# A change to a kernel

A Trainium2 kernel in raw Bass. Each change is traced through the code before it is run; then its result is given, and at the end why.

## The inputs

From the reference program:

~~~python
D_MODEL = 1024
BATCH = 1
SEQ = 512
DEPTH = 1
HEAD_DIM = 64
SB_HEADS = 8
SB_WIDTH = SB_HEADS * HEAD_DIM
RW_HEADS = 8
RW_WIDTH = RW_HEADS * HEAD_DIM
DECAY_LORA = 64
ICLR_LORA = 64
GATE_LORA = 160
N_BRANCHES = 2
SHIFT_WIDTH = 3 * RW_WIDTH + DECAY_LORA + ICLR_LORA + GATE_LORA
IN_COLS = 3 * SB_WIDTH + SHIFT_WIDTH + N_BRANCHES * D_MODEL
N_GROUPS = 4
EXPERTS_PER_GROUP = 8
N_EXPERTS = N_GROUPS * EXPERTS_PER_GROUP
TOP_K_IN_GROUP = 2
D_EXPERT = 512
Q_BLOCK = 128
NORM_EPS = 1e-6
GN_EPS = 64e-5
L2_EPS = 1e-12
kernel_name = 'hybrid_stickbreak_rwkv7_hmoe_block'
_drawn_inputs = setup_inputs
def setup_inputs(seed: int = 0) -> dict:
    key = jax.random.key(seed)
    ks = jax.random.split(key, 32)
    f32 = jnp.float32
    L = DEPTH
    def nrm(k, shape, scale):
        return jax.random.normal(k, shape, f32) * scale
    return {
        'x': nrm(ks[0], (BATCH, SEQ, D_MODEL), 1.0),
        'c': nrm(ks[1], (BATCH, D_MODEL), 1.0),
        'w_mod': nrm(ks[2], (L, D_MODEL, 6 * D_MODEL), 0.5 * D_MODEL ** -0.5),
        'b_mod': nrm(ks[3], (L, 6 * D_MODEL), 0.01),
        'norm_gains': 1.0 + nrm(ks[4], (L, 4, D_MODEL), 0.02),
        'w_in': nrm(ks[5], (L, D_MODEL, IN_COLS), D_MODEL ** -0.5),
        'gate_bias': nrm(ks[6], (L, N_BRANCHES * D_MODEL), 0.01),
        'shift_mu': jax.random.uniform(ks[7], (L, SHIFT_WIDTH), f32),
        'w0': nrm(ks[8], (L, RW_WIDTH), 0.5),
        'w_decay_up': nrm(ks[9], (L, DECAY_LORA, RW_WIDTH), 0.5 * DECAY_LORA ** -0.5),
        'a0': nrm(ks[10], (L, RW_WIDTH), 0.1),
        'w_iclr_up': nrm(ks[11], (L, ICLR_LORA, RW_WIDTH), ICLR_LORA ** -0.5),
        'w_gate_up': nrm(ks[12], (L, GATE_LORA, RW_WIDTH), GATE_LORA ** -0.5),
        'k_k': 0.85 + nrm(ks[13], (L, RW_WIDTH), 0.05),
        'k_a': 1.0 + nrm(ks[14], (L, RW_WIDTH), 0.05),
        'r_k': nrm(ks[15], (L, RW_HEADS, HEAD_DIM), 0.1),
        'lnx_w': 1.0 + nrm(ks[16], (L, RW_WIDTH), 0.02),
        'lnx_b': nrm(ks[17], (L, RW_WIDTH), 0.01),
        'w_o_sb': nrm(ks[18], (L, SB_WIDTH, D_MODEL), SB_WIDTH ** -0.5),
        'w_o_rw': nrm(ks[19], (L, RW_WIDTH, D_MODEL), RW_WIDTH ** -0.5),
        'w_out': nrm(ks[20], (L, D_MODEL, D_MODEL), D_MODEL ** -0.5),
        'w_group': nrm(ks[21], (L, D_MODEL, N_GROUPS), D_MODEL ** -0.5),
        'w_router': nrm(ks[22], (L, D_MODEL, N_EXPERTS), D_MODEL ** -0.5),
        'w_up1': nrm(ks[23], (L, N_EXPERTS, D_MODEL, D_EXPERT), D_MODEL ** -0.5),
        'w_up3': nrm(ks[24], (L, N_EXPERTS, D_MODEL, D_EXPERT), D_MODEL ** -0.5),
        'w_down': nrm(ks[25], (L, N_EXPERTS, D_EXPERT, D_MODEL), D_EXPERT ** -0.5),
    }
def setup_inputs(seed=0):
    import zlib
    import numpy as np
    out = dict(_drawn_inputs(seed))
    spreads = {}
    factors = {'gate_bias': 7.372, 'k_k': 4.407, 'lnx_w': 3.122, 'lnx_b': 8.0}
    for name, (base, spread) in spreads.items():
        noise = np.random.default_rng([zlib.crc32(name.encode()), seed]).standard_normal(out[name].shape)
        drawn = base * np.exp(spread * noise) if base else spread * noise
        out[name] = __import__('jax').numpy.asarray(drawn.astype(out[name].dtype))
    for name, factor in factors.items():
        out[name] = (out[name] * factor).astype(out[name].dtype)
    return out
~~~

## The kernel

This version passes the check below. Parts that the changes do not touch are left out, as marked.

~~~python
from contextlib import ExitStack
import numpy as np
import concourse.bass as bass
from concourse import mybir
F32 = mybir.dt.float32
F32R = mybir.dt.float32r
I32 = mybir.dt.int32
ALU = mybir.AluOpType
ACT = mybir.ActivationFunctionType
AX = mybir.AxisListType.X
P = 128
T = 512
# ... lines 13 to 16 left out
FT = W // P
HD = 64
NH = 8
C = 64
NCH = T // C
# ... lines 22 to 24 left out
CAP = 64
# ... lines 26 to 91 left out
def build(nc, x, c, w_mod, b_mod, gains, w_in, gate_bias, shift_mu, w0, w_decay_up, a0, w_iclr_up, w_gate_up,
# ... lines 93 to 95 left out
    with ctx:
        def sb(name, shape, dt=F32):
# ... lines 98 to 105 left out
        with (nc.sbuf_tensor("results", [P, D], F32R) as yo, nc.sbuf_tensor("key_rows", [P, 2, T], F32) as key_rows,
# ... lines 107 to 136 left out
        with nc.sbuf_tensor("under_back", [P, 12 * 2048 + 512], F32), nc.sbuf_tensor("back", [P, NSET, T], F32R) as back:
# ... lines 138 to 152 left out
        idx_i = sb("idx_i", [P, MAXB], I32)
        idx_now = sb("idx_now", [P, NSET], I32)
        nblk_i = sb("nblk_i", [1, 24], I32)
        ps = ctx.enter_context(nc.psum_tensor("ps", [P, 8, 512], F32))
        psf = ps[:, :, :].rearrange("p b n -> p (b n)")
        def K(name):
            a, w = CONST[name]
            return cst[:, a:a + w]
# ... lines 161 to 167 left out
        eps_rms, eps_gn, one, nowhere = (K("eps")[:, i:i + 1] for i in range(4))
# ... lines 169 to 175 left out
        s_MT, s_X, s_XT, s_Mak, s_Mrb, s_Mrk, s_W = 10, 11, 12, 14, 3, 7, 6
        s_H, s_y, s_y2 = 6, 10, 12
# ... lines 178 to 182 left out
        tok = {i: arena[:, i, :].rearrange("p (c f d) -> p c f d", c=NCH, f=FT) for i in (s_Vt, s_Bt, s_Kt, s_H)}
        chk = {i: arena[:, i, :].rearrange("p (f c t) -> p f c t", f=FT, c=NCH)
               for i in (s_MT, s_X, s_XT, s_Mak, s_Mrb, s_Mrk, s_W, s_B, s_Kd)}
# ... lines 186 to 219 left out
        sil, hid, hidT = (S(13, 1)[:, 256 * i:256 * i + 256] for i in range(3))
        acc = x1
        x1_stored, x1_rows = ([S(i)[:, D * h:D * h + D] for i in (0, 1, 15, 16)] for h in range(2))
        route2 = ST[:, :, :].rearrange("p b n -> p (b n)")
# ... lines 224 to 229 stand in the diff
            return a.rearrange("p (j q k) -> p j q k", j=2, k=KD // 2)
        def in_row_order(a):
            return a.rearrange("p (j q k) -> p q j k", j=2, k=KD // 2)
        def row_order(a):
# ... lines 234 to 238 left out
        def up_pair(u, k):
# ... lines 240 to 242 left out
            first, step = ((8, 2), (0, 15))[u - 1]
            return arena[:, first + q:first + q + step + 1:step, o:o + 512]
# ... lines 245 to 279 left out
        gram_done, gram_evac, invw_done, invw_evac, invx_done, invx_evac, invt_done, invt_evac = (sem(n) for n in (
            "gram_done", "gram_evac", "invw_done", "invw_evac", "invx_done", "invx_evac", "invt_done", "invt_evac"))
        hp_done, hp_evac, zc_done, zc_evac, sa_done, sa_evac, st_done, st_evac, yc_done, yc_evac = (sem(n) for n in (
            "hp_done", "hp_evac", "zc_done", "zc_evac", "sa_done", "sa_evac", "st_done", "st_evac", "yc_done", "yc_evac"))
# ... lines 284 to 320 left out
        HP_BANK = (0, 1, 6, 7)
# ... lines 322 to 328 left out
        EARLY = (0, 2, 1, 3)
# ... lines 330 to 341 left out
        before = {}
# ... lines 343 to 368 left out
        def ring_place(n):
            if slot_of[n] >= 5:
                return S({5: 6, 6: 11}[slot_of[n]], 2)
            at = {3: 4096, 4: 4096 + 2048}.get(slot_of[n], 4096 * slot_of[n])
# ... lines 373 to 421 left out
        def _(sp):
            sp.wait_ge(params_in, 16 * N_SMALL)
            for n, (name, src, width, sl) in enumerate(chunk_table):
# ... lines 425 to 449 left out
                sp.dma_start(ring_place(n).rearrange("p (k n) -> p k n", k=src.shape[1]), src).then_inc(ring_in[sl], 16)
# ... lines 451 to 521 left out
        def _(pool):
# ... lines 523 to 564 left out
            def output_weight_lower(half, k):
                pool.wait_ge(w_rounded, W_ROUNDED + KD * half + k + 1)
                nc.gpsimd.tensor_tensor(wo_lo[half][k], chunk(("WO1", "WO0")[half], KD)[:, k, :], wo_hi[half][k].bitcast(F32), ALU.subtract).then_inc(w_split, 1)
# ... lines 568 to 610 left out
        def _(act):
            links = [0]
            def link(ins):
                links[0] += 1
                ins.then_inc(act_link, 1)
# ... lines 616 to 645 left out
            def weight_upper(n):
# ... lines 647 to 650 left out
                A(upper(n), chunk(name, KD)[:, ks, cols], ACT.Copy).then_inc(w_rounded, 1)
            weight_upper(0)
            weight_upper(1)
            for k in range(KD):
# ... lines 655 to 663 left out
                A(h_hi[:, k, :], h_first[:, k, :], ACT.Copy).then_inc(h_rounded, 1)
            g = 0
            def evac(dst, func, **kw):
                nonlocal g
                act.wait_ge(pa_done, g + 1)
                bank = ps[:, g % 6, 0:T]
                ins = A(dst, bank[0:dst.shape[0], :], func, **kw)
                ins.then_inc(pa_evac, 1)
# ... lines 672 to 687 left out
            for f in range(FT):
                evac(S4(s_g)[:, f, :], ACT.Copy)
# ... lines 690 to 697 left out
            for f in range(FT):
                weight_upper(N_RW + 4 + f)
                evac(S4(s_q)[:, f, :], ACT.Copy, scale=HD ** -0.5)
            for f in range(FT):
                weight_upper(N_RW + 8 + f)
                evac(S4(s_ka)[:, f, :], ACT.Copy)
            act.wait_ge(tok_src, 1)
            for t in range(NT):
                evac(S4(s_va)[:, t, :], ACT.Copy)
            for n in range(0, 3 * NCH, 2):
                act.wait_ge(tr_done, n + 1)
                cc, dst = n % NCH, tok[(s_Vt, s_Bt, s_Kt)[n // NCH]]
                src = ps[0:64, n % 6, :].rearrange("p (f d) -> p f d", f=FT)
                A(dst[0:64, cc, :, :], src[:, :, 0:64], ACT.Copy)
                A(dst[64:128, cc, :, :], src[:, :, 64:128], ACT.Copy).then_inc(tr_act, 1)
            act.wait_ge(lora_in, 16 * 5)
            A(tri_r[:, 0, :], K("ntri"), ACT.Copy)
            A(tri_r[:, 1, :], K("nones"), ACT.Copy).then_inc(lora_tri, 1)
# ... lines 716 to 724 left out
            def round_term(h):
                act.wait_ge(sp_masked, h + 1)
                A(sp_hi[h % 2], e_buf[h % 2], ACT.Copy).then_inc(sp_rounded, 1)
# ... lines 728 to 733 left out
            def values_out(p):
                act.wait_ge(av_all, 2 * p + 2)
                A(S4(s_q)[:, p, :], ps[:, 6, :], ACT.Copy).then_inc(ysb_ready, 1)
# ... lines 737 to 746 left out
                gate_out(2 * p + 1)
            values_out(NH // 2 - 1)
            eyeb = K("eye").rearrange("p (o t) -> p o t", o=1).broadcast_to((P, FT * NCH, C))
            for place in (s_X, s_W):
# ... lines 751 to 769 stand in the diff
                act.wait_ge(mix_done, KD + n + 1)
                if n >= 2:
                    act.wait_ge(sb_gated, n - 1)
                A(osb[:, n % 2, :], ps[:, 2 + n % 2, :], ACT.Copy).then_inc(osb_evac, 1)
            swap_halves(0)
# ... lines 775 to 780 left out
            for n in range(5 * FT):
                w_out_of_psum(n)
                if n % FT == FT - 1:
                    output_evac(n // FT + 3)
                    if n // FT < 3:
                        at = slice(2 * (n // FT), 2 * (n // FT) + 2)
                        A(h_hi[:, at, :], hT[:, at, :], ACT.Copy)
            act.wait_ge(dve_chunk, 8)
            act.wait_ge(sb_gated, KD)
            A(h_kept[:, :, :], hT[:, 6:KD, :], ACT.Copy).then_inc(h_rounded, 1)
            def gate_upper(i):
# ... lines 792 to 794 left out
                    arrived(act, f"GR{n // 2}")
                if i % 2 == 0 and n >= 2:
                    act.wait_ge(mix_done, 2 * KD + n - 1)
                A(hi, whole_, ACT.Copy).then_inc(w_rounded, 1)
            gate_upper(0)
# ... lines 800 to 810 stand in the diff
            act.dma_start(mod_dram.rearrange("m (f p) -> (m f) p", p=P), prow[0:32, :]).then_inc(rows_moved, 16)
            act.wait_ge(h_split[1], KD // 2 + 1)
            A(h_hi[:, 6:KD, :], hT[:, 6:KD, :], ACT.Copy).then_inc(h_rounded, 1)
            gate_upper(2)
            gate_upper(3)
# ... lines 816 to 818 left out
            for cc in range(NCH):
# ... lines 820 to 822 left out
                A(SAs[:, cc % 2, :].rearrange("p (g b v) -> p g b v", b=2, v=HD),
                  ps[:, 4:6, 256:384].rearrange("p b (g v) -> p g b v", v=HD), ACT.Copy).then_inc(sa_evac, 1)
                act.wait_ge(yc_done, cc + 1)
                for a in (0, HD):
                    A(S4(s_y)[a:a + HD, :, C * cc:C * cc + C],
                      ps[HD - a:2 * HD - a, 7 if cc % 2 else 0, 0:256].rearrange("p (f t) -> p f t", f=FT),
                      ACT.Copy).then_inc(yc_evac, 1)
# ... lines 830 to 844 left out
            for f in range(FT):
                act.wait_ge(yrw_ready, f + 1)
                A(y_hi[f], S4(s_y)[:, f, :], ACT.Copy).then_inc(h_rounded, 1)
# ... lines 848 to 850 left out
            def output_weight_upper(half, k):
                A(wo_hi[half][k], chunk(("WO1", "WO0")[half], KD)[:, k, :], ACT.Copy).then_inc(w_rounded, 1)
            arrived(act, "WO1")
            for k in range(KD):
                output_weight_upper(0, k)
                act.wait_ge(merged_ready, k + 1)
                A(m_hi[k], merged[:, k, :], ACT.Copy).then_inc(h_rounded, 1)
# ... lines 858 to 866 left out
            for t in range(NT):
# ... lines 868 to 873 left out
                if t == NT - 1:
                    act.wait_ge(x1T_done, NT + 1)
                    A(x1T[:, t % 2, 0:4, :], ps[:, 2, :].rearrange("p (k t) -> p k t", k=4), ACT.Copy).then_inc(x1T_evac, 1)
# ... lines 877 to 879 left out
                if t < NT - 1:
                    act.wait_ge(x1T_done, t + 1)
                    A(x1T[:, t % 2, :, :], psf[:, 1024 * (t % 2):1024 * (t % 2) + D].rearrange("p (k t) -> p k t", k=KD),
                      ACT.Copy).then_inc(x1T_evac, 1)
# ... lines 884 to 893 left out
            A(hrow[0], ps[:, 0, :], ACT.Copy).then_inc(rows_moved, 1)
            act.wait_ge(factor_ready, 2)
            act.wait_ge(hg_done, 1)
            for k in range(KD):
                at = P * (k % 4) + CAP * (k // 4)
                A(hgT[:, k, :], ps[:, 0, at:at + CAP], ACT.Identity, scale=V("A1", k), bias=V("SH1", k)).then_inc(hg_ready, 1)
# ... lines 900 to 923 left out
            for t in range(NT):
                if t < 2:
                    A(row_order(x1_rows[t]), in_row_order(x1_stored[t]), ACT.Copy, scale=std2[:, t:t + 1]).then_inc(x1_ready, 1)
# ... lines 927 to 933 left out
        def _(dve):
            links = [0]
            def link(ins):
                links[0] += 1
                ins.then_inc(dve_link, 1)
                dve.wait_ge(dve_link, links[0])
            TT, TS, STT, CP = (nc.vector.tensor_tensor, nc.vector.tensor_scalar, nc.vector.scalar_tensor_tensor,
# ... lines 941 to 948 left out
            def mod_rows_out(j):
                dve.wait_ge(mod_done, j + 1)
                row, half = EARLY[j] // 2, EARLY[j] % 2
                CP(acc_e[:, row, 512 * half:512 * half + 512], ps[:, 5 + j % 2, :]).then_inc(acc_ready, 1)
            def late_steps(j, ks):
# ... lines 954 to 956 left out
                for k in ks:
                    if k == 0:
                        ins = TS(acc, src[:, k, :], V("silc", 0), None, ALU.mult)
                    else:
                        ins = STT(acc, src[:, k, :], V("silc", k), acc, ALU.mult, ALU.add)
# ... lines 962 to 980 left out
            def modulation_columns(half):
                at = 4 * half
                dve.wait_ge(modcol_done, half + 1)
                TT(V("SH1", at, 4), ps[:, 7, at:at + 4], V("bmod", at, 4), ALU.add)
                link(TT(V("A1", at, 4), ps[:, 7, 8 + at:12 + at], V("bmod", 8 + at, 4), ALU.add))
                STT(V("A1", at, 4), V("A1", at, 4), 1.0, V("g0", at, 4), ALU.add, ALU.mult).then_inc(modcol_ready, 1)
            def odd_rows(half):
                dve.wait_ge(modcol_ready, half + 1)
# ... lines 989 to 1019 left out
            for f in range(FT):
                ins = TS(S4(s_kk)[:, f, :], S4(s_k)[:, f, :], V("kk", f), None, ALU.mult)
            link(ins)
            TT(S(s_kk2), S(s_kk), S(s_kk), ALU.mult).then_inc(kk2_ready, 1)
            for f in range(FT):
                dve.wait_ge(pa_evac, 15 + f + 1)
                for cc in range(NCH):
                    sl = slice(C * cc, C * cc + C)
                    ins = nc.vector.tensor_tensor_scan(S4(s_cum)[:, f, sl], K("ones")[:, 0:C], S4(s_sig)[:, f, sl], 0.0,
# ... lines 1029 to 1042 left out
            ARv = S(s_AR, 2).rearrange("p (g a t) -> p g a t", a=2, t=C)
            P3 = lambda i: S(i).rearrange("p (g t) -> p g t", t=C)
# ... lines 1045 to 1047 left out
            for f in range(FT):
                ins = TS(S4(s_a)[:, f, :], S4(s_a)[:, f, :], V("ka", f), V("omka", f), ALU.mult, ALU.add)
            link(ins)
            link(TT(S(s_k), S(s_k), S(s_a), ALU.mult))
            weight_lower(N_RW + 6)
            for f in range(FT):
                ins = STT(S4(s_a)[:, f, :], S4(s_r)[:, f, :], V("rk", f), S4(s_k)[:, f, :], ALU.mult, ALU.mult)
            ins.then_inc(bonus_in, 1)
            TT(ARv[:, :, 1, :], P3(s_r), P3(s_P), ALU.mult)
            weight_lower(N_RW + 7)
            link(CP(PC[:, :], P3(s_P)[:, :, C - 1]))
            link(TT(S(s_Kd), S(s_k), S(s_Pi), ALU.mult))
            pcb = PC[:, :].rearrange("p (g o) -> p g o", o=1).broadcast_to((P, FT * NCH, C))
# ... lines 1061 to 1069 left out
            for n in range(1, 3 * NCH, 2):
                dve.wait_ge(tr_done, n + 1)
                cc, dst = n % NCH, tok[(s_Vt, s_Bt, s_Kt)[n // NCH]]
# ... lines 1073 to 1087 left out
            own = eb[:, 0:2048].rearrange("p (j q n) -> p j q n", j=4, q=4)
            dve.wait_ge(av_all, NH)
            for j in range(NH):
                dve.wait_ge(lcol_done, j + 1)
                TT(own[:, j % 4], ps[:, LATE_BANK[j], :].rearrange("p (q n) -> p q n", q=4),
                   K("ident").rearrange("p (o n) -> p o n", o=1).broadcast_to((P, 4, P)), ALU.mult).then_inc(lcol_evac, 1)
                dve.wait_ge(lcol_evac, j + 1)
                ins = nc.vector.tensor_reduce(modc[:, 4 * j:4 * j + 4].rearrange("p (q o) -> p q o", o=1), own[:, j % 4], AX, ALU.add)
            dve.wait_ge(av_all, NH)
            eyeb = K("eye").rearrange("p (o t) -> p o t", o=1).broadcast_to((P, FT * NCH, C))
            link(CP(P3(s_XT), eyeb))
            dve.wait_ge(eye_copied, 2)
            def mk(name, k=0):
                return K(name)[:, 64 * k:64 * k + 64].rearrange("p (o t) -> p o t", o=1).broadcast_to((P, NCH, C))
            def late_columns():
                link(TT(modc, modc, V("bl", 0, 32), ALU.add))
                for m, (plus, gi) in enumerate(((0.0, 0), (0.0, None), (1.0, 1), (0.0, 2))):
                    if gi is not None:
                        ins = STT(V("modc", 8 * m, 8), V("modc", 8 * m, 8), plus, V("gl", 8 * gi, 8), ALU.add, ALU.mult)
                link(ins)
                by_col = lambda m: V("modc", 8 * m, 8).rearrange("p (k o) -> p k o", o=1).broadcast_to((P, KD, NG + E))
                dve.wait_ge(wr_in, 32)
                TT(shift_wr, wr[:, :, :], by_col(1), ALU.mult)
                TT(wr[:, :, :], wr[:, :, :], by_col(2), ALU.mult).then_inc(modc_ready, 1)
            for f in range(FT):
                BA = psf[:, 0:1024].rearrange("p (c a t) -> p c a t", c=NCH, a=2)
# ... lines 1114 to 1123 stand in the diff
                dve.wait_ge(gram_done, 3 * f + 3)
                TT(chk[s_Mak][:, f], KA[:, :, 0, :], mk("strictU"), ALU.mult)
# ... lines 1126 to 1143 stand in the diff
                hi, lo, whole_ = gate_half(i)
                dve.wait_ge(w_rounded, N_UNITS + i + 1)
                TT(lo, whole_, hi.bitcast(F32), ALU.subtract).then_inc(w_split, 1)
            PCv = PC[:, :].rearrange("p (f c) -> p f c", c=NCH)
            f4 = lambda a: a.rearrange("p (f v) -> p f v", f=FT)
# ... lines 1149 to 1155 stand in the diff
                    dve.wait_ge(sa_done, cc)
                    TT(pairs(Zs), ps[:, 4:6, 0:128].rearrange("p b (g v) -> p g b v", v=HD),
                       tok[s_H][:, cc, :, :].rearrange("p (g b) v -> p g b v", b=2), ALU.add).then_inc(zc_evac, 1)
                if cc < NCH - 1:
                    if cc == 0:
                        dve.wait_ge(st_done, 1)
                        CP(ST[:, 1, :], ps[:, 6, 0:256]).then_inc(st_evac, 1)
                    else:
                        dve.wait_ge(st_evac, cc)
                        pc1 = PCv[:, :, cc:cc + 1].broadcast_to((P, FT, HD))
# ... lines 1166 to 1200 left out
            bc = lambda a, n: a.broadcast_to((P, a.shape[1], n))
            ident3 = K("ident").rearrange("p (o q) -> p o q", o=1)
            io = K("iota64").rearrange("p (o n) -> p o n", o=1)
# ... lines 1204 to 1211 left out
            def choose(t0):
                t1 = t0 + 2
                of = lambda a: a[:, t0:t1]
                def first_max(vals, n, mx, oh_, tmp, idx):
                    link(TT(of(tmp), of(vals), bc(of(mx), n), ALU.is_lt))
                    link(STT(of(tmp), of(tmp), 64.0, io[:, :, 0:n].broadcast_to((P, 2, n)), ALU.mult, ALU.add))
                    link(nc.vector.tensor_reduce(of(idx), of(tmp), AX, ALU.min))
                    link(TT(of(oh_), io[:, :, 0:n].broadcast_to((P, 2, n)), bc(of(idx), n), ALU.is_equal))
# ... lines 1220 to 1222 left out
                og = of(ohg).rearrange("p t (g o) -> p t g o", o=1).broadcast_to((P, 2, NG, EG))
# ... lines 1224 to 1266 left out
            TT(picked, picked, o1(of_first).broadcast_to((P, NT, CAP)), ALU.mult).then_inc(factor_ready, 1)
# ... lines 1268 to 1281 left out
            TT(tm12, oh12, base.rearrange("p (o e) -> p o e", o=1).broadcast_to((P, N2, E)), ALU.mult).then_inc(factor_ready, 1)
# ... lines 1283 to 1298 left out
            for i in range(N2):
                TS(ohb[:, i, :], K("iota64")[:, 0:MAXB], blk_[:, i:i + 1], K("dest")[:, i:i + 1], ALU.is_equal, ALU.mult).then_inc(factor_ready, 1)
# ... lines 1301 to 1304 left out
            def rows_turned_in(count):
                dve.wait_ge(hg_done, count)
                for k in range(KD):
                    at = P * (k % 4) + CAP * (k // 4)
# ... lines 1309 to 1332 left out
            CP(slot_key, K("slot")[:, 0:NSET]).then_inc(back_step, 1)
# ... lines 1334 to 1386 left out
            for i in range(N2):
                TS(ohw[:, i, :], K("iota64")[:, 0:MAXB], blk_[:, i:i + 1], routf[:, i:i + 1], ALU.is_equal, ALU.mult).then_inc(factor_ready, 1)
# ... lines 1389 to 1426 left out
        def _(pe):
# ... lines 1428 to 1439 left out
            def mod_columns(i):
                pe.wait_ge(acc_ready, i + 1)
                row, half = EARLY[i] // 2, EARLY[i] % 2
# ... lines 1443 to 1516 left out
            for f in range(FT):
# ... lines 1518 to 1521 left out
                mm(ps[:, 6 + f % 2, :], K("blk"), S4(s_kk2)[:, f, :], start=True, stop=True).then_inc(pd_done, 1)
            for n in range(N_RW + 1, len(proj_tiles)):
                project(n)
            def bonus_sums():
                pe.wait_ge(bonus_in, 1)
                for f in range(FT):
                    if f >= 2:
                        pe.wait_ge(bonus_ready, f - 1)
                    mm(ps[:, 6 + f % 2, :], K("blk"), S4(s_bonus)[:, f, :], start=True, stop=True).then_inc(pd_done, 1)
            banks = [group() for _ in range(NT)]
            for n in range(len(proj_tiles), N_UNITS):
                pe.wait_ge(w_split, n + 1)
                for kk in range(2):
                    k = 2 * (n - len(proj_tiles)) + kk
                    hi, lo = upper(n)[:, kk, :], lower(n)[:, kk, :]
                    for t in range(NT):
                        at, b = slice(P * t, P * t + P), banks[t]
# ... lines 1539 to 1578 left out
            def values(p):
                pe.wait_ge(gs_evac, 2 * p + 2)
                pe.wait_ge(att_masked, 2 * p + 2)
                for j in range(NT):
                    for a in (0, HD):
                        h = 2 * p + a // HD
                        last = mm(ps[a:a + HD, 6, P * j:T], S4(s_va)[:, j, HD * h:HD * h + HD],
                                  e_buf[h % 2][:, OFF[j]:OFF[j] + WID[j]], start=(j == 0), stop=(j == NT - 1),
                                  skip_group_check=True)
                last.then_inc(av_all, 2)
            def gate(branch, n, ks, bank):
# ... lines 1590 to 1597 left out
                if branch == "GR":
                    for k in ks:
# ... lines 1600 to 1605 left out
                        mm(ps[:, bank, :], hi[:, k % 4, :], h_hi[:, k, :], start=(k == 0), stop=False)
                        mm(ps[:, bank, :], hi[:, k % 4, :], h_lo_late[k], start=False, stop=False)
                        last = mm(ps[:, bank, :], lo[:, k % 4, :], h_hi[:, k, :], start=False, stop=(k == KD - 1))
# ... lines 1609 to 1612 left out
                for k in ks:
                    last = mm(ps[:, bank, :], w[:, k, P * (n % 2):P * (n % 2) + P], hT[:, k, :], start=(k == 0), stop=(k == KD - 1))
# ... lines 1615 to 1642 left out
            def late_sum(j):
# ... lines 1644 to 1646 left out
                mm(ps[:, LATE_BANK[j], :], K("ones"), acc_l[j], start=True, stop=True).then_inc(lcol_done, 1)
# ... lines 1648 to 1650 left out
            for f in range(FT):
                def products(src, o):
                    for cc in range(NCH):
                        for a in (0, HD):
                            last = mm(psf[a:a + HD, o + P * cc:o + P * cc + P], chk[src][a:a + HD, f, cc, :],
                                      AR[a:a + HD, f, cc, :, :].rearrange("p a t -> p (a t)"), start=True, stop=True,
                                      skip_group_check=True)
# ... lines 1658 to 1668 left out
                for cc in range(NCH):
                    for a in (0, HD):
                        last = mm(ps[a:a + HD, 4 + f % 2, C * cc:C * cc + C], AR[a:a + HD, f, cc, 0, :],
                                  chk[s_B][a:a + HD, f, cc, :], start=True, stop=True, skip_group_check=True)
                last.then_inc(gram_done, 1)
                if f >= 1:
                    pe.wait_ge(gram_evac, 3 * f)
                products(s_Kd, 3072)
            pe.wait_ge(gram_evac, 3 * FT)
# ... lines 1678 to 1714 stand in the diff
                    w_product(n)
                    attention_output(n // FT + 3, (n % FT,))
                if n >= 1:
                    pe.wait_ge(invw_evac, n)
                    pe.wait_ge(invt_swap, FT)
                    if n - 1 >= FT:
                        pe.wait_ge(invt_evac, n - FT)
# ... lines 1722 to 1724 left out
            pe.wait_ge(invt_evac, 5 * FT)
            pe.wait_ge(osb_evac, KD)
            pe.wait_ge(modc_ready, 1)
            tr(ps[0:32, 3, 0:P], V("modc", 0, 32), ident)
            for k in range(KD):
                last = mm(ps[:, 3, P:P + NG + E], K("ones"), shift_wr[:, k, :], start=(k == 0), stop=(k == KD - 1),
# ... lines 1731 to 1742 stand in the diff
            fa = [(f, a) for f2 in range(0, FT, 2) for a in (0, HD) for f in (f2, f2 + 1)]
            for cc in range(NCH):
                cur = ST[:, cc % 2, :]
                def gate_part(at):
                    n, k = divmod(GR_PART * cc + at, KD)
                    gate("GR", n, (k, k + 1), 2 + n % 2)
                gate_part(0)
                if cc:
                    pe.wait_ge(st_evac, cc)
                    for f, a in fa:
                        o = other_half(f, cc, a)
                        last = mm(ps[o:o + HD, 4 + f % 2, HD * (f // 2):HD * (f // 2) + HD], AR[a:a + HD, f, cc, 0, :],
                                  cur[a:a + HD, HD * f:HD * f + HD], start=True, stop=True, skip_group_check=True)
# ... lines 1756 to 1758 left out
                for f, a in fa:
                    i = other_half(f, cc, a)
                    last = mm(ps[a:a + HD, 4 + f % 2, 256 + HD * (f // 2):256 + HD * (f // 2) + HD], chk[s_XT][i:i + HD, f, cc, :],
                              Zs[i:i + HD, HD * f:HD * f + HD], start=True, stop=True, skip_group_check=True)
                last.then_inc(sa_done, 1)
                gate_part(4)
                pe.wait_ge(sa_evac, cc + 1)
                sa = SAs[:, cc % 2, :]
                yb = 7 if cc % 2 else 0
# ... lines 1768 to 1774 stand in the diff
                            if step < 2 and cc < NCH - 1:
                                turn, rows_, cols = (tok[s_Bt], sa, slice(HD * f, HD * f + HD)) if step == 0 else (
                                    tok[s_Kt], tok[s_Vt][:, cc, f, :], slice(0, HD))
                                last = mm(ps[a:a + HD, 6, HD * f:HD * f + HD], turn[a:a + HD, cc, f, :], rows_[a:a + HD, cols],
                                          start=(step == 0), stop=(step == 1), skip_group_check=True)
                                if (f, step, a) == (FT - 1, 1, HD):
                                    last.then_inc(st_done, 1)
                            if step > 0 or cc:
                                turn, moved = ((cur[:, HD * f:HD * f + HD], AR[:, f, cc, 1, :]),
                                               (sa[:, HD * f:HD * f + HD], chk[s_Mrb][:, f, cc, :]),
                                               (tok[s_Vt][:, cc, f, :], chk[s_Mrk][:, f, cc, :]))[step]
                                last = mm(ps[HD - a:2 * HD - a, yb, HD * f:HD * f + HD], turn[a:a + HD], moved[a:a + HD],
                                          start=(step == (0 if cc else 1)), stop=(step == 2), skip_group_check=True)
                last.then_inc(yc_done, 1)
            pe.wait_ge(yc_evac, 2 * NCH)
            for f in range(FT):
                mm(ps[:, GN_BANK[f], :], K("blk"), S4(s_y)[:, f, :], start=True, stop=True).then_inc(gn_sum, 1)
            pe.wait_ge(st_evac, NCH - 1)
            pe.wait_ge(zc_evac, NCH)
            for f in range(FT):
                pe.wait_ge(gn_sq, f + 1)
                pe.wait_ge(yrw_mean, f + 1)
                mm(ps[:, GN_BANK[4 + f], :], K("blk"), S4(s_y2)[:, f, :], start=True, stop=True).then_inc(gn_sqsum, 1)
# ... lines 1798 to 1800 left out
            for f in range(KD):
# ... lines 1802 to 1805 left out
                for k in range(FT):
# ... lines 1807 to 1809 left out
                    at = slice(P * f, P * f + P)
                    mm(ps[:, f % 4, :], orw_hi[k][:, at], y_hi[k], start=(k == 0), stop=False)
                    mm(ps[:, f % 4, :], orw_hi[k][:, at], y_lo[:, k, :], start=False, stop=False)
                    last = mm(ps[:, f % 4, :], orw_lo[k][:, at], y_hi[k], start=False, stop=(k == FT - 1))
                last.then_inc(mix_done, 1)
            def transposes_x1(t):
                if t:
                    pe.wait_ge(x1T_evac, t)
                for half in (1, 0):
                    pe.wait_ge(x1_ready, 2 * t + 2 - half)
                    for k in range(4 * half, 4 * half + 4):
                        last = tr(psf[:, 1024 * (t % 2) + P * k:1024 * (t % 2) + P * k + P], x1[:, t, P * k:P * k + P], ident)
                    if t == NT - 1 or half == 0:
                        last.then_inc(x1T_done, 1)
            def router_logits(t):
                pe.wait_ge(x1T_evac, t + 1 if t < NT - 1 else NT + 1)
                for k in range(KD):
                    last = mm(ps[:, 4 + t, 0:NG + E], x1T[:, t % 2, k, :], wr[:, k, :], start=(k == 0),
                              stop=(k == KD - 1), skip_group_check=True)
                last.then_inc(logit_done, 1)
            def output_products(half, t, k):
                if t == 0:
                    pe.wait_ge(h_split[1], H_SPLIT + k + 1)
                    pe.wait_ge(w_split, W_SPLIT + KD * half + k + 1)
                at, bank = slice(P * t, P * t + P), 4 * half + t
                mm(ps[:, bank, :], m_hi[k][:, at], wo_hi[half][k], start=(k == 0), stop=False)
                mm(ps[:, bank, :], m_lo[k][:, at], wo_hi[half][k], start=False, stop=False)
                return mm(ps[:, bank, :], m_hi[k][:, at], wo_lo[half][k], start=False, stop=(k == KD - 1))
# ... lines 1838 to 1889 left out
            def turned(u):
# ... lines 1891 to 1894 left out
            def send_back(u, t, bank):
                for h in range(2):
                    ins = mm(ps[:, bank + h, :], back[:, u, P * t:P * t + P], yo[:, 512 * h:512 * h + 512], start=True, stop=True)
# ... lines 1898 to 2010 left out
~~~

## The check

Each version is built for the chip and then run in the instruction-level simulator with its race detector on. The run must end, and the outputs must be finite and agree with the reference within bounds. A version can fail by a data race, a semaphore race, a deadlock, NaN or inf, wrong values, a read of memory that it has not written, or a refusal by the build. The simulator fills memory that was never written with NaN and refuses most reads of bytes that still belong to an earlier tile.

## Change 1, to the kernel above

~~~diff
--- before.py
+++ after.py
@@ -224,6 +224,8 @@
         key, w_slot, w_now, std2 = route2[:, 0:2 * NT], route2[:, 8:8 + MAXB], route2[:, 64:64 + NSET], route2[:, 72:72 + NT]
         slot_key = route2[:, 80:80 + NSET]
         selw = SAs[:, :, :].rearrange("p b n -> p (b n)")[:, 0:2 * NT * MAXB].rearrange("p (c t b) -> p c t b", c=2, t=NT)
+        def level_half(a, k, odd):
+            return a.rearrange("p (b h s) -> p b h s", h=2, s=2 ** k)[:, :, odd, :]
         def by_halves(a):
             return a.rearrange("p (q j k) -> p j q k", j=2, k=KD // 2)
         def halves_of(a):
@@ -751,19 +753,18 @@
                 A(S(place).rearrange("p (g t) -> p g t", t=C), eyeb, ACT.Copy).then_inc(eye_copied, 1)
             act.wait_ge(gs_evac, KD)
             A(merged[:, :, :], merged[:, :, :], ACT.Sigmoid).then_inc(gs_ready, 1)
-            def by_parity(a):
-                return a.rearrange("p (c h) t -> p h c t", h=2)
             def w_out_of_psum(n):
                 act.wait_ge(invw_done, n + 1)
                 if n >= FT:
                     act.wait_ge(invt_done, n - FT + 1)
                 else:
                     act.wait_ge(invt_swap, n + 1)
-                A(by_parity(chk[s_W][:, n % FT]), ps[:, 0:2, 0:256].rearrange("p h (c t) -> p h c t", t=C),
-                  ACT.Copy).then_inc(invw_evac, 1)
+                k = n // FT + 1
+                A(level_half(chk[s_W][:, n % FT].rearrange("p (u c) t -> p (u c t)", u=2), k, 0).rearrange("p (u b) s -> p u b s", u=2),
+                  ps[:, 0:2, 0:128].rearrange("p u (b s) -> p u b s", s=2 ** k), ACT.Copy).then_inc(invw_evac, 1)
             def swap_halves(f):
                 act.wait_ge(gram_evac, 3 * f + 1)
-                turned = lambda i, a: by_parity(chk[i][a:a + HD, f])[:, 1 - f % 2]
+                turned = lambda i, a: chk[i][a:a + HD, f, 4 * (1 - f % 2):4 * (1 - f % 2) + 4]
                 A(turned(s_XT, HD), turned(s_W, 0), ACT.Copy)
                 A(turned(s_XT, 0), turned(s_W, HD), ACT.Copy).then_inc(invt_swap, 1)
             def output_evac(n):
@@ -800,11 +801,9 @@
             gate_upper(1)
             for b in range(4):
                 act.wait_ge(hp_done, 2 * (b // 2) + 2)
-                for f0 in range(2):
-                    first = 4 * (b // 2) + (b + f0) % 2
-                    A(tok[s_H][:, first:first + 3:2, f0::2, :],
-                      ps[:, HP_BANK[b], :].rearrange("p (c f d) -> p c f d", c=2, f=FT)[:, :, f0::2, :],
-                      ACT.Copy).then_inc(hp_evac, 1)
+                four = 4 * (b // 2)
+                A(tok[s_H][:, four:four + 4, (b + b // 2) % 2::2, :], ps[:, HP_BANK[b], :].rearrange("p (c f d) -> p c f d", c=4, f=2),
+                  ACT.Copy).then_inc(hp_evac, 1)
             act.wait_ge(modc_turned, 1)
             A(shift_row, ps[:, 3, P:P + NG + E], ACT.Copy)
             link(A(prow[0:32, :], ps[0:32, 3, 0:P], ACT.Copy))
@@ -1114,10 +1113,11 @@
                 KA = psf[:, 3072:4096].rearrange("p (c a t) -> p c a t", c=NCH, a=2)
                 MM = ps[:, 4 + f % 2, :].rearrange("p (c t) -> p c t", c=NCH)
                 dve.wait_ge(gram_done, 3 * f + 1)
+                own, crossed = (slice(4 * u, 4 * u + 4) for u in (f % 2, 1 - f % 2))
                 TT(chk[s_MT][:, f], BA[:, :, 0, :], mk("strictU"), ALU.mult)
-                nc.vector.copy_predicated(chk[s_XT][:, f, f % 2::2], mk("lvlU")[:, 0:NCH // 2].bitcast(I32), BA[:, f % 2::2, 0, :])
-                nc.vector.copy_predicated(chk[s_W][:, f, 1 - f % 2::2], mk("lvlU")[:, 0:NCH // 2].bitcast(I32),
-                                          BA[:, 1 - f % 2::2, 0, :])
+                nc.vector.copy_predicated(chk[s_XT][:, f, own], mk("lvlU")[:, 0:NCH // 2].bitcast(I32), BA[:, own, 0, :])
+                nc.vector.copy_predicated(chk[s_W][:, f, crossed], mk("lvlU")[:, 0:NCH // 2].bitcast(I32),
+                                          BA[:, crossed, 0, :])
                 dve.wait_ge(gram_done, 3 * f + 2)
                 TT(chk[s_Mrb][:, f], BA[:, :, 1, :], mk("inclU"), ALU.mult).then_inc(gram_evac, 1)
                 nc.vector.copy_predicated(chk[s_X][:, f], mk("lvlL").bitcast(I32), MM).then_inc(gram_evac, 1)
@@ -1126,18 +1126,24 @@
                 TT(chk[s_Mrk][:, f], KA[:, :, 1, :], mk("inclU"), ALU.mult).then_inc(gram_evac, 1)
                 if f == FT - 1:
                     late_columns()
-            def mk4(name, k):
-                return K(name)[:, 64 * k:64 * k + 64].rearrange("p (o u t) -> p o u t", o=1, u=1).broadcast_to((P, 2, NCH // 2, C))
+            def level_mask(name, k, odd, chunks):
+                half = level_half(K(name)[:, 64 * k:64 * k + 64], k, odd).rearrange("p (o b) s -> p o b s", o=1)
+                return half.broadcast_to((P, chunks, half.shape[2], 2 ** k)).bitcast(I32)
             for n in range(5 * FT):
                 k, f = n // FT + 1, n % FT
                 if k < 5:
                     dve.wait_ge(invx_done, n + 1)
-                    X_new = ps[:, 4:6, 0:256].rearrange("p h (c t) -> p h c t", t=C)
-                    nc.vector.copy_predicated(chk[s_X][:, f].rearrange("p (c h) t -> p h c t", h=2), mk4("lvlL", k).bitcast(I32),
-                                              X_new).then_inc(invx_evac, 1)
+                    for u in range(2):
+                        four = chk[s_X][:, f, NCH // 2 * u:NCH // 2 * u + NCH // 2].rearrange("p c t -> p (c t)")
+                        ins = nc.vector.copy_predicated(
+                            level_half(four, k, 0).rearrange("p (c b) s -> p c b s", c=NCH // 2), level_mask("lvlL", k, 0, NCH // 2),
+                            ps[:, 4 + u, 0:128].rearrange("p (c b s) -> p c b s", c=NCH // 2, s=2 ** k))
+                    ins.then_inc(invx_evac, 1)
                 dve.wait_ge(invt_done, n + 1)
-                nc.vector.copy_predicated(chk[s_XT][:, f], mk("lvlU", k).bitcast(I32),
-                                          ps[:, 6 + n % 2, :].rearrange("p (c t) -> p c t", c=NCH)).then_inc(invt_evac, 1)
+                nc.vector.copy_predicated(
+                    level_half(chk[s_XT][:, f].rearrange("p c t -> p (c t)"), k, 1).rearrange("p (c b) s -> p c b s", c=NCH),
+                    level_mask("lvlU", k, 1, NCH),
+                    ps[:, 6 + n % 2, 0:256].rearrange("p (c b s) -> p c b s", c=NCH, s=2 ** k)).then_inc(invt_evac, 1)
             dve.wait_ge(h_rounded, KD + 1)
             TT(h_kept[:, :, :], hT[:, 6:KD, :], h_kept[:, :, :].bitcast(F32), ALU.subtract).then_inc(h_split[1], 1)
             for i in range(2):
@@ -1149,7 +1155,7 @@
             pairs = lambda a: a.rearrange("p (g b v) -> p g b v", b=2, v=HD)
             for cc in range(NCH):
                 if cc == 0:
-                    dve.wait_ge(hp_evac, 8)
+                    dve.wait_ge(hp_evac, 4)
                     CP(Zs[:, :], tok[s_H][:, 0, :, :].rearrange("p f v -> p (f v)")).then_inc(zc_evac, 1)
                 else:
                     dve.wait_ge(zc_done, cc)
@@ -1678,37 +1684,40 @@
             for n in range(len(GRAM_FILL), 3):
                 attention_output(n, range(FT))
             def other_half(f, cc, a):
-                return a if (f + cc) % 2 == 0 else HD - a
+                return a if (f + cc // 4) % 2 == 0 else HD - a
+            BANKS_IN_TURN = (0, 4, 1, 5, 2, 6, 3, 7)
+            def half_place(bank, cc, k):
+                return bank[:, C // 2 * cc:C // 2 * cc + C // 2].rearrange("p (b s) -> p b s", s=2 ** k)
             def w_product(n):
                 k, f = n // FT + 1, n % FT
                 if k > 1:
                     pe.wait_ge(invx_evac, n - FT + 1)
                 if n >= 1:
                     pe.wait_ge(invw_evac, n)
-                for cc in range(NCH):
+                for cc in BANKS_IN_TURN:
                     for a in (0, HD):
                         o = other_half(f, cc, a)
-                        last = mm(ps[o:o + HD, cc % 2, C * (cc // 2):C * (cc // 2) + C], chk[s_MT][a:a + HD, f, cc, :],
-                                  chk[s_X][a:a + HD, f, cc, :], start=True, stop=True, skip_group_check=True)
+                        last = mm(half_place(ps[o:o + HD, cc // 4, :], cc % 4, k), chk[s_MT][a:a + HD, f, cc, :],
+                                  level_half(chk[s_X][a:a + HD, f, cc, :], k, 0), start=True, stop=True, skip_group_check=True)
                 last.then_inc(invw_done, 1)
             def x_product(n):
-                f = n % FT
+                k, f = n // FT + 1, n % FT
                 if n >= 1:
                     pe.wait_ge(invx_evac, n)
-                for cc in range(NCH):
+                for cc in BANKS_IN_TURN:
                     for a in (0, HD):
                         i = other_half(f, cc, a)
-                        last = mm(ps[a:a + HD, 4 + cc % 2, C * (cc // 2):C * (cc // 2) + C], chk[s_XT][i:i + HD, f, cc, :],
-                                  chk[s_W][i:i + HD, f, cc, :], start=True, stop=True, skip_group_check=True)
+                        last = mm(half_place(ps[a:a + HD, 4 + cc // 4, :], cc % 4, k), chk[s_XT][i:i + HD, f, cc, :],
+                                  level_half(chk[s_W][i:i + HD, f, cc, :], k, 0), start=True, stop=True, skip_group_check=True)
                 last.then_inc(invx_done, 1)
             def xt_product(n):
-                f = n % FT
+                k, f = n // FT + 1, n % FT
                 if n >= 2:
                     pe.wait_ge(invt_evac, n - 1)
                 for cc in range(NCH):
                     for a in (0, HD):
-                        last = mm(ps[a:a + HD, 6 + n % 2, C * cc:C * cc + C], chk[s_W][a:a + HD, f, cc, :],
-                                  chk[s_XT][a:a + HD, f, cc, :], start=True, stop=True, skip_group_check=True)
+                        last = mm(half_place(ps[a:a + HD, 6 + n % 2, :], cc, k), chk[s_W][a:a + HD, f, cc, :],
+                                  level_half(chk[s_XT][a:a + HD, f, cc, :], k, 1), start=True, stop=True, skip_group_check=True)
                 last.then_inc(invt_done, 1)
             for n in range(5 * FT + 1):
                 if n < 5 * FT:
@@ -1731,12 +1740,11 @@
                           skip_group_check=True)
             last.then_inc(modc_turned, 1)
             for cc in range(NCH):
-                at = 256 * (cc % 4 // 2)
                 for f in range(FT):
-                    bank = HP_BANK[2 * (cc // 4) + (f + cc) % 2]
+                    bank, at = HP_BANK[2 * (cc // 4) + (f + cc // 4) % 2], 128 * (cc % 4) + HD * (f // 2)
                     for a in (0, HD):
                         q = other_half(f, cc, a)
-                        last = mm(ps[q:q + HD, bank, at + HD * f:at + HD * f + HD], chk[s_Mak][a:a + HD, f, cc, :],
+                        last = mm(ps[q:q + HD, bank, at:at + HD], chk[s_Mak][a:a + HD, f, cc, :],
                                   tok[s_Vt][a:a + HD, cc, f, :], start=True, stop=True, skip_group_check=True)
                 if cc % 4 == 3:
                     last.then_inc(hp_done, 2)
@@ -1768,7 +1776,7 @@
                 if cc >= 2:
                     pe.wait_ge(yc_evac, 2 * cc - 2)
                 if cc == 0:
-                    pe.wait_ge(hp_evac, 8)
+                    pe.wait_ge(hp_evac, 4)
                 for f in range(FT):
                     for step in range(3):
                         for a in (0, HD):
~~~

### Trace

1. Hunks in order.
 - `level_half(a, k, odd)` is new: it splits the last axis into pairs of 2^k-wide blocks and keeps one block of each pair.
 - ACT `w_out_of_psum` copies banks 0:2, columns 0:128, into half the columns of `chk[s_W]`. `swap_halves` takes four adjacent chunks instead of every second one. `by_parity` goes.
 - The ACT `hp_evac` loop issues one copy per bank, four increments in all.
 - The DVE gram loop uses slices `own` and `crossed`.
 - DVE level evacuations: two `copy_predicated` for X (banks 4, 5), one for XT (bank 6 or 7, columns 0:256), with `level_mask` in place of `mk4`.
 - `hp_evac` waits go from 8 to 4 on DVE and PE.
 - PE: `other_half` uses `cc // 4`; the three products emit 32 columns per chunk; HP placement changes.

2. Does halving the columns keep the algebra? The update is X += mask(X M X). `w_product` has stationary `chk[s_MT]` and so gives W = M X. `x_product` gives X W, and `xt_product` gives W^T XT. By its name and use, `lvlL` at level k selects odd row blocks and even column blocks, while `lvlU` selects even rows and odd columns. The constant's definition is left out. X therefore needs only the even columns of X W, hence the even columns of W, hence the even columns of X as moving data: `level_half(chk[s_X]..., k, 0)` and `level_half(chk[s_W]..., k, 0)`. XT needs the odd columns of XT: `level_half(chk[s_XT]..., k, 1)`. The three choices agree.

3. `xt_product` still loads all 64 columns of `chk[s_W][a:a + HD, f, cc, :]` as stationary, yet ACT now refreshes only half. What do the odd columns hold, and where do they go? A stationary column becomes an output row, so odd W columns fill odd-block rows of the bank, which `lvlU` does not select. Their content must still be finite. At k=1 it is `eyeb`, copied to `S(s_W)` under `eye_copied`, plus the predicated gram values in crossed chunks. At later k it is an earlier level's W. All of it is written and finite, and none of it reaches XT.

4. Shapes for `w_out_of_psum`, k=1: 512 columns give b=128, s=2; splitting u=2 gives [P,2,64,2]. The source, 128 columns with s=2, is [P,2,64,2]. k=3: [P,2,16,8] on both sides. k=5: [P,2,4,32] on both. Chunk 4u+c lands at columns 32c of bank u, as `half_place(ps[o:o + HD, cc // 4, :], cc % 4, k)` writes; cc=7 goes to bank 1, columns 96:128. Everything read has been written.

5. X evacuation, k=1: `four` is 256 wide; level_half gives b=64, and c=4 gives [P,4,16,2]. The mask, 64 wide, gives b=16, broadcast to (P,4,16,2). Source: 128 = 4·16·2. k=4: [P,4,2,16] throughout. XT at k=5: [P,8,1,32], mask b=1, source 256 = 8·1·32. Three free dimensions were already in use by the old destination, "p (c h) t -> p h c t", whose strides do not merge, so the pattern size is accepted for this instruction. Each instruction reads one PSUM tensor only, as the Trainium skill's PSUM page requires; the mask is in SBUF.

6. The X evacuation is two instructions with the increment on the second only. Could PE read `chk[s_X]`, or overwrite bank 4, before the first finishes? The Trainium skill's PSUM page calls the VectorE queue strict FIFO, and its VectorE page says the next op does not start until the pipe empties. Both start at partition 0 and neither depends on the other, so completion of the second covers the first. `invx_evac` still rises by one per n, matching `invx_evac, n - FT + 1`.

7. Do the halves agree after the parity change? For f=0, crossed is u=1, chunks 4:8; `other_half(0, 4, 0)` is 64. Gram writes XT at `own` (0:4) and W at `crossed` (4:8); `swap_halves(0)` turns chunks 4*(1-0)=4:8 from W to the other half of XT. For f=1, crossed is chunks 0:4, and `other_half(1, 0, 0)` is 64. For f=3 the result is as for f=1. XT own is unflipped and XT crossed flipped, as `chk[s_XT][i:i + HD, ...]` reads. W is written at o and read at i, and `xt_product` keeps a to a in whichever half holds the chunk. Consistent.

8. Row tiles in one bank and quadrant: can two row tiles meet? In `w_product`, bank 0 has cc//4=0, so for one f the output half o always comes from the same a; bank 1 likewise. With f=0: bank 0 takes 0→0 and 64→64; bank 1 takes 0→64 and 64→0. BANKS_IN_TURN does not break that. The next f flips the mapping, but `pe.wait_ge(invw_evac, n)` stands first. `x_product` has the same shape, with `invx_evac, n`. `xt_product` is always a to a.

9. HP: cc=0, f=0 goes to bank index 0, column 0; f=1 to index 1, column 0; f=2 to index 0, column 64; cc=3, f=3 to index 1, 384+64=448, ending at 512. cc=4, f=0 goes to index 2+1=3. Inside a bank, (f+cc//4)%2 is fixed, so the row tile per half is fixed. Evacuation b=0 takes f start 0, b=1 start 1, b=2 (2+1)%2=1, b=3 0. For b=2, cc//4=1 and the sum is even, so f is odd: start 1 agrees. Shapes are [P,4,2,64] on each side, and the four copies cover all of `tok[s_H]`.

10. Counts: `hp_done` reaches 2 at cc=3 and 4 at cc=7; ACT waits 2,2,4,4. `hp_evac` ends at 4, and both printed waits ask 4. That covers every copy before y writes bank 0 or 7, or state writes bank 6. Before HP, PE has waited `invt_evac, 5 * FT`, and `invw_evac` n for n up to 5·FT, so banks 0, 1, 6 and 7 are drained. Slot 6 (`s_W` = `s_H`) is rewritten only after `hp_done`, behind all reads of W.

11. Chunk recurrence: in bank 4+f%2, state goes row a → o and sums go row i → a. In the crossed case both reach each half from the opposite row tile, so they agree. The mapping flips only from cc=3 to cc=4, and PE has already passed `pe.wait_ge(sa_evac, 4)`. Zs inherits H's halves and is read at `Zs[i:i + HD, ...]`. y uses unflipped `sa` and `cur`.

12. Names: `own` is rebound in the DVE function from an `eb` view to a slice; its printed uses all precede the loop. `by_parity` and `mk4` have no printed use left; lines 775 to 780 and others are not shown. `k` is now set in `x_product` and `xt_product`. The 2-wide moving runs at k=1 are legal as far as printed; the Trainium skill gives no minimum run for a moving operand.

13. Weighing: no fault follows from any step. The riskiest new access is the full-W stationary read with stale odd columns. It is closed by the `level_mask("lvlU", k, 1, NCH)` predicate, which never selects those rows, and by the identity copied into `s_W` beforehand. Residual risk lies in unseen uses of removed names and in operand patterns. The forecast is a pass.

Verdict before the run: it passes the check (chance of passing: 88 in 100).

### Result

The version passed the check. It also gave the right result on a Trainium2 chip.

## Why change 1 passed

A near version failed with a data race:

~~~text
PsumBankConflict: PSUM bank conflict (core 0): PE WRITE(ps) and the earlier PE WRITE(ps) both use PSUM bank 1, partitions 0-31, and nothing orders them: the earlier instruction is PE instruction #1358 and engine PE is only synchronized with PE instructions through #1346. PSUM collision: two Tensor Engine matmuls from different row tiles (stationary operands at SBUF partitions 64 and 0, tiling mode 64x64) write the same PSUM bank quadrant (partitions 0-63 and 0-63) without ordering. The PE array runs different row tiles of one tiling mode concurrently; on trn2 this is NRT error 1004 (PSUM_COLLISION) at 4 or more fp32 columns per matmul and silently wrong sums at 1-2 columns.
[cut]
~~~

From that version to this one (the hunks that bear on the fault; 5 others are left out):

~~~diff
--- before.py
+++ after.py
@@ -767,5 +765,5 @@
             def swap_halves(f):
                 act.wait_ge(gram_evac, 3 * f + 1)
-                turned = lambda i, a: by_parity(chk[i][a:a + HD, f])[:, 1 - f % 2]
+                turned = lambda i, a: chk[i][a:a + HD, f, 4 * (1 - f % 2):4 * (1 - f % 2) + 4]
                 A(turned(s_XT, HD), turned(s_W, 0), ACT.Copy)
                 A(turned(s_XT, 0), turned(s_W, HD), ACT.Copy).then_inc(invt_swap, 1)
@@ -1118,8 +1114,9 @@
                 MM = ps[:, 4 + f % 2, :].rearrange("p (c t) -> p c t", c=NCH)
                 dve.wait_ge(gram_done, 3 * f + 1)
+                own, crossed = (slice(4 * u, 4 * u + 4) for u in (f % 2, 1 - f % 2))
                 TT(chk[s_MT][:, f], BA[:, :, 0, :], mk("strictU"), ALU.mult)
-                nc.vector.copy_predicated(chk[s_XT][:, f, f % 2::2], mk("lvlU")[:, 0:NCH // 2].bitcast(I32), BA[:, f % 2::2, 0, :])
-                nc.vector.copy_predicated(chk[s_W][:, f, 1 - f % 2::2], mk("lvlU")[:, 0:NCH // 2].bitcast(I32),
-                                          BA[:, 1 - f % 2::2, 0, :])
+                nc.vector.copy_predicated(chk[s_XT][:, f, own], mk("lvlU")[:, 0:NCH // 2].bitcast(I32), BA[:, own, 0, :])
+                nc.vector.copy_predicated(chk[s_W][:, f, crossed], mk("lvlU")[:, 0:NCH // 2].bitcast(I32),
+                                          BA[:, crossed, 0, :])
                 dve.wait_ge(gram_done, 3 * f + 2)
                 TT(chk[s_Mrb][:, f], BA[:, :, 1, :], mk("inclU"), ALU.mult).then_inc(gram_evac, 1)
@@ -1688,6 +1685,6 @@
                 attention_output(n, range(FT))
             def other_half(f, cc, a):
-                return a if (f + cc) % 2 == 0 else HD - a
-            BANKS_IN_TURN = (0, 5, 2, 7, 4, 1, 6, 3)
+                return a if (f + cc // 4) % 2 == 0 else HD - a
+            BANKS_IN_TURN = (0, 4, 1, 5, 2, 6, 3, 7)
             def half_place(bank, cc, k):
                 return bank[:, C // 2 * cc:C // 2 * cc + C // 2].rearrange("p (b s) -> p b s", s=2 ** k)
~~~

The easiest place to break is the 64x64 tiling inside one PSUM bank. The TensorE page keeps matmul completion in program order, but the PSUM page forbids two row tiles from writing one bank quadrant without synchronisation, and the message applies that rule.

In this version `half_place(ps[o:o + HD, cc // 4, :], ...)` chooses the bank by `cc // 4`, and `return a if (f + cc // 4) % 2 == 0 else HD - a` chooses the row tile by the same quotient. For one `f`, each half of a bank therefore has a single row tile. The next `f` waits for `invw_evac`.

The near version's `other_half` used `(f + cc) % 2`. With its order `(0, 5, 2, 7, 4, 1, 6, 3)` and `f` = 0, chunks 5 and 7 write bank 1 crossed (row 64 to partitions 0-63). Chunk 4 then writes the same partitions from row 0. That matches the message: bank 1, stationary operands at 64 and 0, PE against PE. The message names neither loop; `w_product` at its first trip is likely.

The passing kernel before the change used bank `cc % 2` beside parity `(f + cc) % 2`, so bank and row tile also moved together.

The trace in hindsight. The forecast was right. Step 8 decided it: bank 0 takes 0→0 and 64→64, bank 1 takes 0→64 and 64→0, with `invw_evac` before the mapping flips; the near run shows that this is the real hazard. Steps 9 and 11 apply the same test to HP and the chunk recurrence, and their numbers recount correctly. Two reasons in the trace are wrong, though neither changes the forecast. Step 6 drops the VectorE page's qualification that a next op that is not held starts earlier; both copies start at partition 0, so by that page's model the second is not held, and the emptied pipe does not show that its completion covers the first. Step 3 says that at later k the odd columns hold an earlier level's W, but columns 62 and 63 of each chunk are odd at every level and keep their first content, which is still written and masked out. Step 2 rested on the left-out definition of `lvlL` and `lvlU`, and step 12 on unprinted uses of removed names; the passing run settles both, along with the operand patterns accepted in step 5.

To carry over. When chunks are moved to other PSUM banks, check that the function choosing the row tile still uses the same index as the one choosing the bank, so that no bank quadrant receives two row tiles without a wait.
